# A change to a kernel

A Trainium2 kernel in raw Bass. Each change is traced through the code before it is run; then its result is given, and at the end why.

## The inputs

From the reference program:

~~~python
D_MODEL = 1024
BATCH = 1
SEQ = 256
DEPTH = 2
DEC_BATCH = 8
DEC_SEQ = 1
PAST_LEN = 2048
PAGE_SIZE = 128
SSD_HEADS = 16
SSD_HEAD_DIM = 64
SSD_INNER = SSD_HEADS * SSD_HEAD_DIM
SSD_GROUPS = 2
SSD_STATE = 128
SSD_CONV_DIM = SSD_INNER + 2 * SSD_GROUPS * SSD_STATE
CONV_WIDTH = 4
CHUNK = 128
LRU_HEADS = 16
LRU_BLOCK = 64
LRU_WIDTH = LRU_HEADS * LRU_BLOCK
LRU_C = 8.0
MIX_WIDTH = SSD_INNER + LRU_WIDTH
IN_WIDTH = SSD_INNER + SSD_CONV_DIM + SSD_HEADS + 2 * LRU_WIDTH
D_FF = 2816
N_EXPERTS = 8
TOP_K = 2
D_FF_EXPERT = 3584
N_DENSE = (DEPTH + 1) // 2
N_MOE = DEPTH // 2
EPS = 1e-6
kernel_name = "hymba_ssd_rglru_moe_step"
~~~

The reference program's inputs, by name, type and shape:

~~~text
x_prompt: float32 [1, 256, 1024]
x_sample: float32 [8, 1, 1024]
state_ssd: float32 [2, 8, 16, 64, 128]
state_ssd_conv: float32 [2, 8, 3, 1536]
state_lru: float32 [2, 8, 1024]
state_lru_conv: float32 [2, 8, 3, 1024]
ln_mix: float32 [2, 1024]
w_in: float32 [2, 1024, 4624]
ssd_conv_w: float32 [2, 4, 1536]
ssd_conv_b: float32 [2, 1536]
ssd_dt_bias: float32 [2, 16]
ssd_A_log: float32 [2, 16]
ssd_D: float32 [2, 16]
ssd_norm: float32 [2, 1024]
lru_conv_w: float32 [2, 4, 1024]
lru_conv_b: float32 [2, 1024]
lru_w_a: float32 [2, 16, 64, 64]
lru_b_a: float32 [2, 1024]
lru_w_x: float32 [2, 16, 64, 64]
lru_b_x: float32 [2, 1024]
lru_lambda: float32 [2, 1024]
lru_norm: float32 [2, 1024]
w_out: float32 [2, 2048, 1024]
ln_ffn: float32 [2, 1024]
ffn_w_gate: float32 [1, 1024, 2816]
ffn_w_up: float32 [1, 1024, 2816]
ffn_w_down: float32 [1, 2816, 1024]
moe_w_router: float32 [1, 1024, 8]
moe_w_gate: float32 [1, 8, 1024, 3584]
moe_w_up: float32 [1, 8, 1024, 3584]
moe_w_down: float32 [1, 8, 3584, 1024]
ln_final: float32 [1024]
~~~

## The kernel

This version passes the check below. Parts that the changes do not touch are left out, as marked.

~~~python
from contextlib import ExitStack
import concourse.bass as bass
from concourse import mybir
P = 128
F32 = mybir.dt.float32
I32 = mybir.dt.int32
ALU = mybir.AluOpType
ACT = mybir.ActivationFunctionType
AX = mybir.AxisListType
LAYERS = 2
D = 1024
KD = D // P
TP, NB = 256, 8
T = TP + NB
Q = 128
NC = TP // Q
HEADS, HD, GROUPS, NS = 16, 64, 2, 128
CW = 4
XBC = 1536 // P
XT = 1024 // P
IN_W = 4624
COL_Z, COL_XBC, COL_DT, COL_XL, COL_GATE = 0, 1024, 2560, 2576, 3600
FF = 2816
FT = FF // P
NE, FE = 8, 3584
STEPS = FE // 512
EPS = 1e-6
LRU_C = 8.0
BIG = 1e30
TINY = 1e-30
RING = 6
UNIT = 2048
SLOTS = P
SCATTERS = 7
PAR_LOADS = 2 * 17
SP, PE, ACTE, DVE = (mybir.EngineType.SP, mybir.EngineType.PE, mybir.EngineType.Activation, mybir.EngineType.DVE)
PASSES = 3
JOBS = NE * PASSES
PA = dict(ln_mix=0, conv_w=8, conv_b=56, ssd_norm=68, lru_norm=76, ln_ffn=84, b_a=92, b_x=100, lam=108)
PA_ROWS = 116
PB = dict(lconv_w=0, lconv_b=32, h0=40)
PB_ROWS = 104
PCOLS = PA_ROWS + PB_ROWS + 3 * 96 + 2 * 96
class BankPlan:
    def __init__(self):
        self.count = [0] * 8
        self.where = {}
    def add(self, bank, *name):
        assert name not in self.where, name
        self.where[name] = (bank, self.count[bank])
        self.count[bank] += 1
# ... lines 52 to 55 left out
    def tile(*name):
        pl.add((BA, BB)[tiles[0] % 2], *name)
        tiles[0] += 1
# ... lines 59 to 121 left out
PLAN, TILES = plan_fills()
def dense_units():
    units = []
    def proj(kind, w, l, col, m_tiles, k_parts, last):
        for m in range(0, m_tiles, 2):
            for k0, kn in k_parts:
                units.append((w, l, k0, kn, col + m * P, last(m + 1)))
    for l in range(LAYERS):
        whole = [(0, KD)]
        for kind, col, n in (("xbc", COL_XBC, XBC), ("xl", COL_XL, XT), ("z", COL_Z, XT), ("gate", COL_GATE, XT)):
            proj(kind, "w_in", l, col, n, whole, lambda m, kind=kind, l=l: (kind, l, m))
        proj("out", "w_out", l, 0, KD, [(0, 8), (8, 8)], lambda m, l=l: ("out", l, m))
        if l == 0:
            for m in range(0, FT, 2):
                units.append(("ffn_w_gate", 0, 0, KD, m * P, ("fg", m + 1)))
                units.append(("ffn_w_up", 0, 0, KD, m * P, ("fu", m + 1)))
            proj("fd", "ffn_w_down", 0, 0, KD, [(0, 8), (8, 8), (16, 6)], lambda m: ("fd", m))
    return units
UNITS = dense_units()
def unit_of(kind, l, m):
    last = {"fg": ("fg", m | 1), "fu": ("fu", m | 1), "fd": ("fd", m | 1)}.get(kind, (kind, l, m | 1))
    return [i for i, u in enumerate(UNITS) if u[5] == last]
def trunk(nc, a, o):
    with ExitStack() as ctx:
        def sb(name, shape, dt=F32):
            return ctx.enter_context(nc.sbuf_tensor(name, shape, dt))
        def sem(name):
            return ctx.enter_context(nc.semaphore(name))
        bank = [ctx.enter_context(nc.psum_tensor(f"bank{i}", [P, 512], F32)) for i in range(8)]
# ... lines 151 to 155 left out
        before = sb("before", [P, P])
# ... lines 157 to 167 left out
        decay8 = sb("decay8", [P, LAYERS, XT])
        ndecay8 = sb("ndecay8", [P, LAYERS, XT])
        w_dt = sb("w_dt", [P, KD, HEADS])
        gate_w = sb("gate_w", [P, 2, XT, P])
        wring = sb("wring", [P, RING, UNIT])
        xT = sb("xT", [P, KD, T])
        hn = sb("hn", [P, KD, T])
        rs = sb("rs", [P, 3, T])
        arena = sb("arena", [P, 27200])
        at = [0]
        def carve(*shape):
            n = 1
            for s in shape:
                n *= s
            ap = arena[:, at[0]:at[0] + n]
            at[0] += n
            names = "abcd"[:len(shape)]
            if len(shape) == 1:
                return ap
            return ap.rearrange(f"p ({' '.join(names)}) -> p {' '.join(names)}",
                                **{k: s for k, s in zip(names, shape)})
        raw_seg = at[0]
        raw = carve(XBC, T + 3)
        at[0] = raw_seg
# ... lines 192 to 195 left out
        at[0] = xlraw_at
        ig = carve(XT, T)
        at[0] = xlraw_at
        stf = carve(XT, NS)
        at[0] = xlraw_at + XT * (T + 3)
# ... lines 201 to 206 left out
        at[0] = ygl_at
# ... lines 208 to 212 left out
        at[0] = dtxe_at
# ... lines 214 to 216 left out
        at[0] = r_at
        crow = carve(XBC * P)
        at[0] = r_at + XT * T
        th_at = at[0]
        th = carve(XT, T)
        at[0] = th_at
        lrow = carve(XT * P)
        at[0] = th_at + XT * T
        sq = th
        states = carve(2, XT, NS)
        htf = carve(HEADS * HD)
        prod = htf.rearrange("p (m n) -> p m n", n=NS)
        mixer_end = at[0]
        at[0] = 0
        hid = carve(FT, T)
        silu_t = carve(2, T)
        at[0] = 0
        x_in = carve(3, D)
        par_in = carve(14, P)
        at[0] = 0
        hntok = carve(3, D)
        acc = carve(3, D)
        ysb = carve(D)
        xg = carve(2, 4, P)
        act_g = carve(2, 512)
        act_h = carve(2, 512)
        act_t = carve(2, 4, P)
        logit = carve(3, NE)
        cmp_a = carve(3, NE, NE)
        cmp_b = carve(3, NE, NE)
# ... lines 247 to 256 left out
        sct = carve(3, P)
        m1 = carve(3)
        gsum = carve(3)
        outt = carve(3, D)
        gfin = carve(D)
        ssum = carve(3)
        osc = carve(D)
        assert max(mixer_end, at[0]) <= 27200, (mixer_end, at[0])
        passes = sb("passes", [1, 2], I32)
        most = sb("most", [P, 2])
        dts = sb("dts", [HEADS, 6, T])
        DT, DTA, CUM, DEC, WDEC = 4, 5, 0, 1, 2
        sdt = sb("sdt", [HEADS, 2 * NB + 1])
        diag = sb("diag", [HEADS, HEADS])
        tok = sb("tok", [P, 7, HEADS])
        ecum = sb("ecum", [P, HEADS])
        hexp = sb("hexp", [P, XT, 2 * NB + 1])
        sdx = sb("sdx", [P, XT, NB])
        ysam = sb("ysam", [P, XT, NB])
        cs_t = sb("cs_t", [P, 2, XBC, NB])
        lam_t = sb("lam_t", [P, 4, LAYERS, XT])
        full = [sem(f"full{i}") for i in range(8)]
        evac = [sem(f"evac{i}") for i in range(8)]
        consts_ready = sem("consts_ready")
# ... lines 281 to 286 left out
        w_landed = [sem(f"w_landed{i}") for i in range(RING)]
        st_landed = [sem(f"st_landed{i}") for i in range(2)]
        st_stored = [sem(f"st_stored{i}") for i in range(2)]
        dve_step = sem("dve_step")
        act_step = sem("act_step")
# ... lines 292 to 328 left out
        hrows_out = sem("hrows_out")
# ... lines 330 to 337 left out
        selg_ready = sem("selg_ready")
        sct_zero = sem("sct_zero")
        down_done = sem("down_done")
        acc_done = sem("acc_done")
        picks_ready = sem("picks_ready")
        max_ready = sem("max_ready")
        lexp_ready = sem("lexp_ready")
# ... lines 345 to 354 left out
        def par_rows(i):
            return (PA_ROWS, PB_ROWS, 96, 96, 96, 96, 96)[i % 7]
        def st_view(t, l, b):
            return t[l, b].rearrange("(m h) p n -> (h p) m n", h=2)
        def fill(*name):
            return PLAN.where[name]
        w_view = {k: a[k].rearrange("l (k p) n -> l p k n", p=P)
                  for k in ("w_in", "w_out", "ffn_w_gate", "ffn_w_up", "ffn_w_down")}
        eg = a["moe_w_gate"].rearrange("a e (k p) n -> (a e) p k n", p=P)
        eu = a["moe_w_up"].rearrange("a e (k p) n -> (a e) p k n", p=P)
        ed = a["moe_w_down"].rearrange("a e (k p) n -> (a e) p k n", p=P)
        def col(l, table, name, i=0):
            base = 0 if table is PA else PA_ROWS
            c = base + table[name] + i
            return par[:, l, c:c + 1]
        def ssd_state_cols(l, k):
            c0 = PA_ROWS + PB_ROWS
            return par[:, l, c0:c0 + 288].rearrange("p (b k m) -> p k m b", b=NB, k=3)[:, k]
        def lru_state_cols(l, k):
            c0 = PA_ROWS + PB_ROWS + 288
            return par[:, l, c0:c0 + 192].rearrange("p (b k m) -> p k m b", b=NB, k=3)[:, k]
        moe0 = PLAN.count
        G_BANK, U_BANK, T_BANK, S_BANK = BA, BB, BN, Q0
        Y_BANKS, X_BANKS = (Q1, Q2), (Q3, Q4)
        block = ctx.enter_context(nc.Block())
        def slot_of_unit(i):
            return (i - len(UNITS)) % RING
        landed0 = [sum(slot_of_unit(i) == s for i in range(len(UNITS))) for s in range(RING)]
        @block.sync
        def _(sp):
            for i, (w, l, k0, kn, c, last) in enumerate(UNITS):
                if i >= RING:
                    b, n = fill(*UNITS[i - RING][5])
                    sp.wait_ge(full[b], n + 1)
                s = slot_of_unit(i)
                dst = wring[:, s, 0:kn * 256].rearrange("p (k n) -> p k n", k=kn)
                sp.dma_start(dst, w_view[w][l, :, k0:k0 + kn, c:c + 256]).then_inc(w_landed[s], 16)
            def load(slot, view, e, k0, kn, c, cn):
                dst = wring[:, slot, :].rearrange("p (k n) -> p k n", k=kn)
                src = view[bass.ds(e, 1), :, k0:k0 + kn, c:c + cn].rearrange("a p k n -> p (a k) n")
                sp.dma_start(dst, src).then_inc(w_landed[slot], 16)
            def load_gate(e, s):
                for i in range(2):
                    load(i, eg, e, 4 * i, 4, 512 * s, 512)
            def load_up(e, s):
                for i in range(2):
                    load(2 + i, eu, e, 4 * i, 4, 512 * s, 512)
            def load_down(e, s):
                for i in range(2):
                    load(4 + i, ed, e, 4 * s + 2 * i, 2, 0, D)
            def job(e, j, first):
                for s in range(STEPS + 1):
                    if s < STEPS:
                        if first and s == 0:
                            for i in range(2):
                                b, n = fill(*UNITS[len(UNITS) - RING + i][5])
                                sp.wait_ge(full[b], n + 1)
                            load_gate(e, s)
                            for i in range(2):
                                b, n = fill(*UNITS[len(UNITS) - RING + 2 + i][5])
                                sp.wait_ge(full[b], n + 1)
                            load_up(e, s)
                        else:
                            sp.wait_ge(full[G_BANK], moe0[G_BANK] + j * STEPS + s)
                            load_gate(e, s)
                            sp.wait_ge(full[U_BANK], moe0[U_BANK] + j * STEPS + s)
                            load_up(e, s)
                    if s > 0:
                        if first and s == 1:
                            b, n = fill(*UNITS[-1][5])
                            sp.wait_ge(full[b], n + 1)
                        else:
                            sp.wait_ge(down_done, j * STEPS + s - 1)
                        load_down(e, s - 1)
            job(0, 0, True)
            with sp.Fori(1, NE) as e:
                job(e, e, False)
            sp.wait_ge(passes_ready, 1)
            more = nc.values_load(passes[0:1, 0:1], engines=[SP], min_val=NE, max_val=JOBS)
            with nc.If(more > NE):
# ... lines 435 to 437 left out
            with nc.Else():
                sp.wait_ge(passes_ready, 1)
        @block.gpsimd
        def _(pool):
# ... lines 442 to 445 left out
            def rows(view, tile, r0, n):
                nonlocal np_loads
                pool.dma_start(par_in[r0:r0 + n, tile, :], view).then_inc(par_landed, 16)
                np_loads += 1
# ... lines 450 to 494 left out
            def load_states(l, b):
                pool.dma_start(states[:, b % 2, :, :], st_view(a["state_ssd"], l, b)
                               ).then_inc(st_landed[b % 2], 16)
# ... lines 498 to 559 left out
        def _(pe):
            def begin(*name):
                b, n = fill(*name)
                if n:
                    pe.wait_ge(evac[b], n)
                return bank[b]
            def done(ins, *name):
                ins.then_inc(full[fill(*name)[0]], 1)
            def evacuated(*name):
                b, n = fill(*name)
                pe.wait_ge(evac[b], n + 1)
            def mm(out, lhsT, rhs, start=True, stop=True):
                return nc.tensor.matmul(out, lhsT, rhs, start=start, stop=stop)
            def flip(out, in_):
                k = in_.shape[0]
                return nc.tensor.transpose(out, in_, ident[0:k, 0:k])
            def unit_landed(i):
                s = slot_of_unit(i)
                before_it = sum(slot_of_unit(x) == s for x in range(i))
                pe.wait_ge(w_landed[s], 16 * (before_it + 1))
# ... lines 580 to 594 left out
            def mean_square(name, weight, squares, ready):
                out = begin(*name)
                for i, s in enumerate(squares):
                    ready(i)
                    ins = mm(out[:, 0:T], weight, s, start=i == 0, stop=i == len(squares) - 1)
                done(ins, *name)
# ... lines 601 to 618 left out
                def normed(first, base):
                    return (lambda k: pe.wait_ge(hn_ready, base + k + 1)) if first else None
# ... lines 621 to 765 left out
            done(ins, "rank")
            def gather(bank_ready, filled):
                for i in range(2):
                    out = bank_ready(i)
                    for q in range(4):
                        d0 = (4 * i + q) * P
                        for t in range(3):
                            n = P if t < 2 else NB
                            ins = mm(out[:, q * P:(q + 1) * P], hntok[0:n, t, d0:d0 + P], sel_m[0:n, t, :],
                                     start=t == 0, stop=t == 2)
                    filled(ins, i)
            for t in range(3):
                for h in range(2):
                    evacuated("hntok", t, h)
            pe.wait_ge(selm_ready, 1)
            gather(lambda i: begin("gather", i), lambda ins, i: done(ins, "gather", i))
            def weights_landed(slot, loads):
                pe.wait_ge(w_landed[slot], 16 * (landed0[slot] + loads))
            def gate_or_up(b, slot, n):
                pe.wait_ge(evac[b], moe0[b] + n)
                for k in range(KD):
                    if k % 4 == 0:
                        weights_landed(slot + k // 4, n + 1)
                    w = wring[:, slot + k // 4, :].rearrange("p (k n) -> p k n", k=4)
                    ins = mm(bank[b][:, :], xg[:, k // 4, k % 4, :], w[:, k % 4, :],
                             start=k == 0, stop=k == KD - 1)
                ins.then_inc(full[b], 1)
            def transposes(s, n):
                pe.wait_ge(evac[U_BANK], moe0[U_BANK] + n + 1)
                pe.wait_ge(evac[T_BANK], moe0[T_BANK] + n)
                for i in range(4):
                    ins = flip(bank[T_BANK][:, i * P:(i + 1) * P], act_h[:, s % 2, i * P:(i + 1) * P])
                ins.then_inc(full[T_BANK], 1)
            def down(s, n):
                pe.wait_ge(evac[T_BANK], moe0[T_BANK] + n + 1)
                for k in range(4):
                    if k % 2 == 0:
                        weights_landed(4 + k // 2, n + 1)
                    w = wring[:, 4 + k // 2, :].rearrange("p (k n) -> p k n", k=2)
                    for h in range(2):
                        ins = mm(bank[Y_BANKS[h]][:, :], act_t[:, s % 2, k, :], w[:, k % 2, 512 * h:512 * h + 512],
                                 start=s == 0 and k == 0, stop=s == STEPS - 1 and k == 3)
                ins.then_inc(down_done, 1)
            def scatter(p, n):
                t, h = p // 2, p % 2
                rows = P if t < 2 else NB
                pe.wait_ge(evac[S_BANK], moe0[S_BANK] + n)
                mm(bank[S_BANK][0:rows, :], sct[:, t, 0:rows], ysb[:, 512 * h:512 * h + 512]
                   ).then_inc(full[S_BANK], 1)
            def job(j):
                for s in range(STEPS):
                    n = j * STEPS + s
                    if s == 0:
                        for b in X_BANKS:
                            pe.wait_ge(evac[b], moe0[b] + j)
                    gate_or_up(G_BANK, 0, n)
                    if s > 0:
                        transposes(s - 1, n - 1)
                    gate_or_up(U_BANK, 2, n)
                    if s == 1:
                        pe.wait_ge(ysb_ready, 2 * j + 1)
                    if s > 0:
                        down(s - 1, n - 1)
                        scatter(s - 1, j * SCATTERS + s - 1)
                transposes(STEPS - 1, j * STEPS + STEPS - 1)
                pe.wait_ge(selm_ready, j + 2)
                def ready(i):
                    b = X_BANKS[i]
                    pe.wait_ge(evac[b], moe0[b] + j)
                    return bank[b]
                gather(ready, lambda ins, i: ins.then_inc(full[X_BANKS[i]], 1))
                pe.wait_ge(selg_ready, j + 1)
                pe.wait_ge(evac[S_BANK], moe0[S_BANK] + j * SCATTERS + 6)
                for t in range(3):
                    n = P if t < 2 else NB
                    ins = flip(bank[S_BANK][:, t * P:t * P + n], sel_g[0:n, t, :])
                ins.then_inc(full[S_BANK], 1)
                down(STEPS - 1, j * STEPS + STEPS - 1)
            pe.wait_ge(sct_zero, 1)
            with pe.Fori(0, NE) as j:
                job(j)
# ... lines 847 to 857 left out
        def _(act):
            def filled(*name):
                b, n = fill(*name)
                act.wait_ge(full[b], n + 1)
                return bank[b]
            def evacd(ins, *name):
                ins.then_inc(evac[fill(*name)[0]], 1)
            def evacuated(*name):
                b, n = fill(*name)
                act.wait_ge(evac[b], n + 1)
            def f(out, in_, fn=ACT.Copy, **kw):
                return nc.scalar.activation(out, in_, fn, **kw)
            def rms(name, i):
                out = filled(*name)
                evacd(f(rs[:, i, :], out[:, 0:T], ACT.Sqrt, bias=eps[:, :]), *name)
# ... lines 873 to 882 left out
            for l in range(LAYERS):
# ... lines 884 to 953 left out
                act.wait_ge(ylru_ready, l + 1)
                f(rg[:, :, :], ygl[:, :, :], ACT.Square).then_inc(lsq_ready, 1)
                for g in range(GROUPS):
                    rms(("ssd_norm", l, g), g)
# ... lines 958 to 961 left out
                for m in range(KD):
                    evacuated("out", l, m)
                    f(sq[:, m], xT[:, m], ACT.Square).then_inc(sq_ready, 1)
                rms(("ln_ffn", l), 0)
                if l == 0:
                    for m in range(FT):
                        evacd(f(silu_t[:, m % 2, :], filled("fg", m)[:, 0:T], ACT.Silu), "fg", m)
                    for m in range(KD):
                        evacuated("fd", m)
                        f(sq[:, m], xT[:, m], ACT.Square).then_inc(sq_ready, 1)
            for t in range(3):
                n = P if t < 2 else NB
                for h in range(2):
                    evacd(f(acc[0:n, t, 512 * h:512 * h + 512], filled("xtokf", t, h)[0:n, :]), "xtokf", t, h)
            act.wait_ge(max_ready, 1)
            f(ex[:, :, :], ex[:, :, :], ACT.Exp).then_inc(lexp_ready, 1)
            def job(j):
                for s in range(STEPS + 1):
                    n = j * STEPS + s
                    if s < STEPS:
                        act.wait_ge(full[G_BANK], moe0[G_BANK] + n + 1)
                        f(act_g[:, s % 2, :], bank[G_BANK][:, :], ACT.Silu).then_inc(evac[G_BANK], 1)
                    if s > 0:
                        act.wait_ge(full[T_BANK], moe0[T_BANK] + n)
                        f(act_t[:, (s - 1) % 2].rearrange("p k n -> p (k n)"), bank[T_BANK][:, :]
                          ).then_inc(evac[T_BANK], 1)
                act.wait_ge(down_done, j * STEPS + STEPS)
                for h in range(2):
                    f(ysb[:, 512 * h:512 * h + 512], bank[Y_BANKS[h]][:, :]).then_inc(ysb_ready, 1)
            with act.Fori(0, NE) as j:
                job(j)
            act.wait_ge(passes_ready, 1)
            jobs = nc.values_load(passes[0:1, 0:1], engines=[ACTE], min_val=NE, max_val=JOBS)
            with nc.If(jobs > NE):
                with act.Fori(NE, JOBS) as j:
                    job(j)
            with nc.Else():
                act.wait_ge(passes_ready, 1)
            act.wait_ge(hrows_out, LAYERS * 32)
            for t in range(3):
                n = P if t < 2 else NB
                act.wait_ge(acc_done, 2 * t + 2)
                f(outt[0:n, t, :], acc[0:n, t, :], ACT.Square, accum_out=ssum[0:n, t:t + 1]).then_inc(act_step, 1)
                act.wait_ge(act_step, 2 * t + 1)
                f(ssum[0:n, t:t + 1], ssum[0:n, t:t + 1], ACT.Sqrt, scale=1.0 / D, bias=eps[0:n, :]
                  ).then_inc(act_step, 1)
        @block.vector
        def _(dve):
            steps = [0]
            V = nc.vector
            def link(ins):
                steps[0] += 1
                ins.then_inc(dve_step, 1)
                dve.wait_ge(dve_step, steps[0])
            def filled(*name):
                b, n = fill(*name)
                dve.wait_ge(full[b], n + 1)
                return bank[b]
            def evacd(ins, *name):
                ins.then_inc(evac[fill(*name)[0]], 1)
            def evacuated(*name):
                b, n = fill(*name)
                dve.wait_ge(evac[b], n + 1)
            def stt(out, in0, scalar, in1, op0=ALU.mult, op1=ALU.add):
                return V.scalar_tensor_tensor(out=out, in0=in0, scalar=scalar, in1=in1, op0=op0, op1=op1)
            def tt(out, in0, in1, op):
                return V.tensor_tensor(out, in0, in1, op)
            def over(ap, *shape):
                return ap.unsqueeze(len(ap.shape)).broadcast_to(list(ap.shape) + list(shape))
            def softplus_tail(u, w, lw):
                link(V.tensor_scalar(w, w, -1.0, TINY, ALU.add, ALU.add))
                link(V.reciprocal(w, w))
                link(stt(lw, lw, TINY, w, ALU.add, ALU.mult))
                link(tt(lw, lw, u, ALU.mult))
# ... lines 1036 to 1059 left out
            def normed(name, l, gain):
                evacuated(*name)
                link(V.reciprocal(rs[:, 0, :], rs[:, 0, :]))
                for k in range(KD):
                    stt(hn[:, k, :], xT[:, k, :], col(l, PA, gain, k), rs[:, 0, :], ALU.mult, ALU.mult
                        ).then_inc(hn_ready, 1)
            def conv(l, src, dst, table, w, b, tiles, m):
                link(V.tensor_scalar(dst[:, m, 0:TP], src[:, m, 0:TP], col(l, table, w, m), col(l, table, b, m),
                                     ALU.mult, ALU.add))
                for k in range(1, CW):
                    ins = stt(dst[:, m, 0:TP], src[:, m, k:k + TP], col(l, table, w, k * tiles + m), dst[:, m, 0:TP])
                    if k < CW - 1:
                        link(ins)
                ins.then_inc(conv_ready, 1)
            def conv_sample(l, src, dst, table, w, b, tiles, state):
                c0 = (0 if table is PA else PA_ROWS)
                cols = lambda name, i: par[:, l, c0 + table[name] + i:c0 + table[name] + i + tiles]
                t0, t1 = cs_t[:, 0, 0:tiles, :], cs_t[:, 1, 0:tiles, :]
                link(tt(t0, state(l, 0), over(cols(w, 0), NB), ALU.mult))
                for k in range(1, CW):
                    x = state(l, k) if k < CW - 1 else src[:, :, 3 + TP:3 + T]
                    link(tt(t1, x, over(cols(w, k * tiles), NB), ALU.mult))
                    link(tt(t0, t0, t1, ALU.add))
                tt(dst[:, :, TP:T], t0, over(cols(b, 0), NB), ALU.add).then_inc(conv_ready, 1)
# ... lines 1084 to 1255 left out
                    evacd(V.tensor_copy(hntok[0:n, t, 512 * h:512 * h + 512], filled("hntok", t, h)[0:n, :]),
                          "hntok", t, h)
# ... lines 1258 to 1281 left out
            dve.wait_ge(sct_zero, 1)
            def choose(j, first=False):
                for i, table in enumerate((slot_of, picked_of, gate_of)):
                    ins = V.tensor_copy(cur[:, i, :].unsqueeze(1), table[:, bass.ds(j, 1), :])
                ins.then_inc(cur_ready, 1)
                dve.wait_ge(cur_ready, j + 1)
                for t in range(3):
                    ins = V.tensor_scalar(sel_m[:, t, :], iota[:, :], cur[:, 0, t:t + 1], cur[:, 1, t:t + 1],
                                          ALU.is_equal, ALU.mult)
                ins.then_inc(selm_ready, 1)
            def gated(j):
                dve.wait_ge(selm_ready, j + 1)
                for t in range(3):
                    ins = V.tensor_scalar(sel_g[:, t, :], sel_m[:, t, :], cur[:, 2, t:t + 1], None, ALU.mult)
                ins.then_inc(selg_ready, 1)
            choose(0, True)
            gated(0)
            for i in range(2):
                evacd(V.tensor_copy(xg[:, i].rearrange("p k n -> p (k n)"), filled("gather", i)[:, :]), "gather", i)
            def add_back(p, n):
                t, h = p // 2, p % 2
                rows = P if t < 2 else NB
                dve.wait_ge(full[S_BANK], moe0[S_BANK] + n + 1)
                v = acc[0:rows, t, 512 * h:512 * h + 512]
                return tt(v, v, bank[S_BANK][0:rows, :], ALU.add)
            def job(j):
                for s in range(STEPS):
                    n = j * STEPS + s
                    dve.wait_ge(evac[G_BANK], moe0[G_BANK] + n + 1)
                    dve.wait_ge(full[U_BANK], moe0[U_BANK] + n + 1)
                    tt(act_h[:, s % 2, :], act_g[:, s % 2, :], bank[U_BANK][:, :], ALU.mult
                       ).then_inc(evac[U_BANK], 1)
                    if s > 0:
                        add_back(s - 1, j * SCATTERS + s - 1).then_inc(evac[S_BANK], 1)
                    if s == 3:
                        choose(j + 1)
                for i, b in enumerate(X_BANKS):
                    dve.wait_ge(full[b], moe0[b] + j + 1)
                    V.tensor_copy(xg[:, i].rearrange("p k n -> p (k n)"), bank[b][:, :]).then_inc(evac[b], 1)
                dve.wait_ge(full[S_BANK], moe0[S_BANK] + j * SCATTERS + 7)
                V.tensor_copy(sct[:, 0:2, :], bank[S_BANK][:, 0:2 * P].rearrange("p (t n) -> p t n", t=2))
                V.tensor_copy(sct[:, 2, 0:NB], bank[S_BANK][:, 2 * P:2 * P + NB]).then_inc(evac[S_BANK], 1)
                gated(j + 1)
            for t in range(3):
                for h in range(2):
                    evacuated("xtokf", t, h)
# ... lines 1328 to 1335 left out
            for p in range(6):
                add_back(p, jobs * SCATTERS + p).then_inc(acc_done, 1)
                if p < 5:
                    V.tensor_copy(scratch1[:, :], eps[:, :]).then_inc(evac[S_BANK], 1)
            dve.wait_ge(gfin_landed, 16)
            for t in range(3):
# ... lines 1342 to 1346 left out
_INS = ['x_prompt', 'x_sample', 'state_ssd', 'state_ssd_conv', 'state_lru', 'state_lru_conv', 'ln_mix', 'w_in',
# ... lines 1348 to 1350 left out
_OUTS = [(1, TP, D), (NB, 1, D), (LAYERS, 1, HEADS, HD, NS), (LAYERS, 1, 3, 1536), (LAYERS, 1, D),
         (LAYERS, 1, 3, D), (LAYERS, NB, HEADS, HD, NS), (LAYERS, NB, 3, 1536), (LAYERS, NB, D), (LAYERS, NB, 3, D)]
def kernel(**inputs):
# ... lines 1354 to 1357 left out
    arrays, ins, outs = {}, {}, []
    for name in _INS:
        v = _np.ascontiguousarray(inputs[name])
        arrays[f"in_{name}"] = v
        ins[name] = nc.dram_tensor(f"in_{name}", v.shape, mybir.dt.from_np(v.dtype), kind="ExternalInput").ap()
    for i, shape in enumerate(_OUTS):
        outs.append(nc.dram_tensor(f"out_{i}", shape, F32, kind="ExternalOutput").ap())
# ... lines 1365 to 1368 left out
~~~

## The check

Each version is built for the chip and then run in the instruction-level simulator with its race detector on. The run must end, and the outputs must be finite and agree with the reference within bounds. A version can fail by a data race, a semaphore race, a deadlock, NaN or inf, wrong values, a read of memory that it has not written, or a refusal by the build. The simulator fills memory that was never written with NaN and refuses most reads of bytes that still belong to an earlier tile. The race detector takes semaphore waits and drains, with what follows from them, as order. Queue order serves between TensorE's matmuls and transposes, except in the row-tile case below; on another engine it does not order a compute instruction's write after an earlier compute instruction's read, whatever the distance. It also counts as data races, when nothing orders them, two engines on one PSUM bank and 32-partition quadrant, reads included; two matmuls from different row tiles of one tiling mode into one bank and quadrant; and two Pool instructions in which different Q7 cores both read or both write the same 16 partitions, the cores being counted from each operand's start partition. A wait on an engine's compute instruction covers its earlier compute instructions. Most reads of SBUF or PSUM bytes last written under another tensor's name are refused, padding included.

## Change 1, to the kernel above

~~~diff
--- before.py
+++ after.py
@@ -3,6 +3,7 @@
 from concourse import mybir
 P = 128
 F32 = mybir.dt.float32
+F32R = mybir.dt.float32r
 I32 = mybir.dt.int32
 ALU = mybir.AluOpType
 ACT = mybir.ActivationFunctionType
@@ -30,6 +31,7 @@
 TINY = 1e-30
 RING = 6
 UNIT = 2048
+SPLITS = 3
 SLOTS = P
 SCATTERS = 7
 PAR_LOADS = 2 * 17
@@ -138,6 +140,17 @@
             proj("fd", "ffn_w_down", 0, 0, KD, [(0, 8), (8, 8), (16, 6)], lambda m: ("fd", m))
     return units
 UNITS = dense_units()
+def expert_stream():
+    out = []
+    for s in range(STEPS + 1):
+        if s < STEPS:
+            out += [("g", s, 0), ("g", s, 1), ("u", s, 0), ("u", s, 1)]
+        if s > 0:
+            out += [("d", s - 1, 0), ("d", s - 1, 1)]
+    return out
+STREAM = expert_stream()
+PER_JOB = len(STREAM)
+assert PER_JOB % RING == 0 and PER_JOB % SPLITS == 0
 def unit_of(kind, l, m):
     last = {"fg": ("fg", m | 1), "fu": ("fu", m | 1), "fd": ("fd", m | 1)}.get(kind, (kind, l, m | 1))
     return [i for i, u in enumerate(UNITS) if u[5] == last]
@@ -168,18 +181,33 @@
         decay8 = sb("decay8", [P, LAYERS, XT])
         ndecay8 = sb("ndecay8", [P, LAYERS, XT])
         w_dt = sb("w_dt", [P, KD, HEADS])
-        gate_w = sb("gate_w", [P, 2, XT, P])
         wring = sb("wring", [P, RING, UNIT])
-        xT = sb("xT", [P, KD, T])
-        hn = sb("hn", [P, KD, T])
         rs = sb("rs", [P, 3, T])
-        arena = sb("arena", [P, 27200])
+        passes = sb("passes", [1, 2], I32)
+        most = sb("most", [P, 2])
+        dts = sb("dts", [HEADS, 6, T])
+        DT, DTA, CUM, DEC, WDEC = 4, 5, 0, 1, 2
+        sdt = sb("sdt", [HEADS, 2 * NB + 1])
+        diag = sb("diag", [HEADS, HEADS])
+        tok = sb("tok", [P, 7, HEADS])
+        ecum = sb("ecum", [P, HEADS])
+        hexp = sb("hexp", [P, XT, 2 * NB + 1])
+        sdx = sb("sdx", [P, XT, NB])
+        ysam = sb("ysam", [P, XT, NB])
+        cs_t = sb("cs_t", [P, 2, XBC, NB])
+        lam_t = sb("lam_t", [P, 4, LAYERS, XT])
+        mixer_ctx = ExitStack()
+        arena = mixer_ctx.enter_context(nc.sbuf_tensor("arena", [P, 27200], F32))
+        hn = mixer_ctx.enter_context(nc.sbuf_tensor("hn", [P, KD, T], F32))
+        gate_w = mixer_ctx.enter_context(nc.sbuf_tensor("gate_w", [P, 2, XT, P], F32))
+        xT = mixer_ctx.enter_context(nc.sbuf_tensor("xT", [P, KD, T], F32))
         at = [0]
+        space = [arena]
         def carve(*shape):
             n = 1
             for s in shape:
                 n *= s
-            ap = arena[:, at[0]:at[0] + n]
+            ap = space[0][:, at[0]:at[0] + n]
             at[0] += n
             names = "abcd"[:len(shape)]
             if len(shape) == 1:
@@ -226,21 +254,22 @@
         states = carve(2, XT, NS)
         htf = carve(HEADS * HD)
         prod = htf.rearrange("p (m n) -> p m n", n=NS)
-        mixer_end = at[0]
+        assert at[0] <= 27200, at[0]
         at[0] = 0
         hid = carve(FT, T)
         silu_t = carve(2, T)
         at[0] = 0
         x_in = carve(3, D)
         par_in = carve(14, P)
+        mixer_ctx.close()
+        moe_arena = sb("moe_arena", [P, 13300])
+        space[0] = moe_arena
         at[0] = 0
         hntok = carve(3, D)
         acc = carve(3, D)
         ysb = carve(D)
-        xg = carve(2, 4, P)
         act_g = carve(2, 512)
         act_h = carve(2, 512)
-        act_t = carve(2, 4, P)
         logit = carve(3, NE)
         cmp_a = carve(3, NE, NE)
         cmp_b = carve(3, NE, NE)
@@ -257,24 +286,14 @@
         sct = carve(3, P)
         m1 = carve(3)
         gsum = carve(3)
-        outt = carve(3, D)
+        outt = hntok
         gfin = carve(D)
         ssum = carve(3)
-        osc = carve(D)
-        assert max(mixer_end, at[0]) <= 27200, (mixer_end, at[0])
-        passes = sb("passes", [1, 2], I32)
-        most = sb("most", [P, 2])
-        dts = sb("dts", [HEADS, 6, T])
-        DT, DTA, CUM, DEC, WDEC = 4, 5, 0, 1, 2
-        sdt = sb("sdt", [HEADS, 2 * NB + 1])
-        diag = sb("diag", [HEADS, HEADS])
-        tok = sb("tok", [P, 7, HEADS])
-        ecum = sb("ecum", [P, HEADS])
-        hexp = sb("hexp", [P, XT, 2 * NB + 1])
-        sdx = sb("sdx", [P, XT, NB])
-        ysam = sb("ysam", [P, XT, NB])
-        cs_t = sb("cs_t", [P, 2, XBC, NB])
-        lam_t = sb("lam_t", [P, 4, LAYERS, XT])
+        square_t = carve(D)
+        assert at[0] <= 13300, at[0]
+        xg_hi, xg_lo = (sb(n, [P, 2, 4 * P], F32R) for n in ("xg_hi", "xg_lo"))
+        at_hi, at_lo = (sb(n, [P, 2, 4 * P], F32R) for n in ("at_hi", "at_lo"))
+        w_hi, w_lo = (sb(n, [P, SPLITS, UNIT], F32R) for n in ("w_hi", "w_lo"))
         full = [sem(f"full{i}") for i in range(8)]
         evac = [sem(f"evac{i}") for i in range(8)]
         consts_ready = sem("consts_ready")
@@ -338,6 +357,11 @@
         selg_ready = sem("selg_ready")
         sct_zero = sem("sct_zero")
         down_done = sem("down_done")
+        split_used = sem("split_used")
+        hi_ready = sem("hi_ready")
+        lo_ready = sem("lo_ready")
+        at_hi_ready = sem("at_hi_ready")
+        xg_hi_ready = sem("xg_hi_ready")
         acc_done = sem("acc_done")
         picks_ready = sem("picks_ready")
         max_ready = sem("max_ready")
@@ -393,39 +417,17 @@
                 dst = wring[:, slot, :].rearrange("p (k n) -> p k n", k=kn)
                 src = view[bass.ds(e, 1), :, k0:k0 + kn, c:c + cn].rearrange("a p k n -> p (a k) n")
                 sp.dma_start(dst, src).then_inc(w_landed[slot], 16)
-            def load_gate(e, s):
-                for i in range(2):
-                    load(i, eg, e, 4 * i, 4, 512 * s, 512)
-            def load_up(e, s):
-                for i in range(2):
-                    load(2 + i, eu, e, 4 * i, 4, 512 * s, 512)
-            def load_down(e, s):
-                for i in range(2):
-                    load(4 + i, ed, e, 4 * s + 2 * i, 2, 0, D)
             def job(e, j, first):
-                for s in range(STEPS + 1):
-                    if s < STEPS:
-                        if first and s == 0:
-                            for i in range(2):
-                                b, n = fill(*UNITS[len(UNITS) - RING + i][5])
-                                sp.wait_ge(full[b], n + 1)
-                            load_gate(e, s)
-                            for i in range(2):
-                                b, n = fill(*UNITS[len(UNITS) - RING + 2 + i][5])
-                                sp.wait_ge(full[b], n + 1)
-                            load_up(e, s)
-                        else:
-                            sp.wait_ge(full[G_BANK], moe0[G_BANK] + j * STEPS + s)
-                            load_gate(e, s)
-                            sp.wait_ge(full[U_BANK], moe0[U_BANK] + j * STEPS + s)
-                            load_up(e, s)
-                    if s > 0:
-                        if first and s == 1:
-                            b, n = fill(*UNITS[-1][5])
-                            sp.wait_ge(full[b], n + 1)
-                        else:
-                            sp.wait_ge(down_done, j * STEPS + s - 1)
-                        load_down(e, s - 1)
+                for p, (mat, s, h) in enumerate(STREAM):
+                    if first and p < RING:
+                        b, n = fill(*UNITS[len(UNITS) - RING + p][5])
+                        sp.wait_ge(full[b], n + 1)
+                    else:
+                        sp.wait_ge(lo_ready, j * PER_JOB + p - RING + 1)
+                    if mat == "d":
+                        load(p % RING, ed, e, 4 * s + 2 * h, 2, 0, D)
+                    else:
+                        load(p % RING, eg if mat == "g" else eu, e, 4 * h, 4, 512 * s, 512)
             job(0, 0, True)
             with sp.Fori(1, NE) as e:
                 job(e, e, False)
@@ -779,32 +781,37 @@
                     evacuated("hntok", t, h)
             pe.wait_ge(selm_ready, 1)
             gather(lambda i: begin("gather", i), lambda ins, i: done(ins, "gather", i))
-            def weights_landed(slot, loads):
-                pe.wait_ge(w_landed[slot], 16 * (landed0[slot] + loads))
-            def gate_or_up(b, slot, n):
+            def product(out, a_hi, a_lo, slot, cols, start, stop):
+                for i, (x, w) in enumerate(((a_hi, w_hi), (a_lo, w_hi), (a_hi, w_lo))):
+                    ins = mm(out, x, w[:, slot, cols], start=start and i == 0, stop=stop and i == 2)
+                return ins
+            def gate_or_up(b, j, p, n):
                 pe.wait_ge(evac[b], moe0[b] + n)
-                for k in range(KD):
-                    if k % 4 == 0:
-                        weights_landed(slot + k // 4, n + 1)
-                    w = wring[:, slot + k // 4, :].rearrange("p (k n) -> p k n", k=4)
-                    ins = mm(bank[b][:, :], xg[:, k // 4, k % 4, :], w[:, k % 4, :],
-                             start=k == 0, stop=k == KD - 1)
-                ins.then_inc(full[b], 1)
+                for h in range(2):
+                    pe.wait_ge(lo_ready, j * PER_JOB + p + h + 1)
+                    for k in range(4):
+                        c = slice(k * P, (k + 1) * P)
+                        ins = product(bank[b][:, :], xg_hi[:, h, c], xg_lo[:, h, c], (p + h) % SPLITS,
+                                      slice(512 * k, 512 * k + 512), h == 0 and k == 0, h == 1 and k == 3)
+                    ins.then_inc(split_used if h == 0 else full[b], 1)
             def transposes(s, n):
                 pe.wait_ge(evac[U_BANK], moe0[U_BANK] + n + 1)
                 pe.wait_ge(evac[T_BANK], moe0[T_BANK] + n)
                 for i in range(4):
                     ins = flip(bank[T_BANK][:, i * P:(i + 1) * P], act_h[:, s % 2, i * P:(i + 1) * P])
                 ins.then_inc(full[T_BANK], 1)
-            def down(s, n):
+            def down(s, j, p, n):
                 pe.wait_ge(evac[T_BANK], moe0[T_BANK] + n + 1)
                 for k in range(4):
                     if k % 2 == 0:
-                        weights_landed(4 + k // 2, n + 1)
-                    w = wring[:, 4 + k // 2, :].rearrange("p (k n) -> p k n", k=2)
+                        pe.wait_ge(lo_ready, j * PER_JOB + p + k // 2 + 1)
+                    c = slice(k * P, (k + 1) * P)
                     for h in range(2):
-                        ins = mm(bank[Y_BANKS[h]][:, :], act_t[:, s % 2, k, :], w[:, k % 2, 512 * h:512 * h + 512],
-                                 start=s == 0 and k == 0, stop=s == STEPS - 1 and k == 3)
+                        ins = product(bank[Y_BANKS[h]][:, :], at_hi[:, s % 2, c], at_lo[:, s % 2, c],
+                                      (p + k // 2) % SPLITS, slice(1024 * (k % 2) + 512 * h, 1024 * (k % 2) + 512 * h + 512),
+                                      s == 0 and k == 0, s == STEPS - 1 and k == 3)
+                    if k == 1:
+                        ins.then_inc(split_used, 1)
                 ins.then_inc(down_done, 1)
             def scatter(p, n):
                 t, h = p // 2, p % 2
@@ -818,14 +825,14 @@
                     if s == 0:
                         for b in X_BANKS:
                             pe.wait_ge(evac[b], moe0[b] + j)
-                    gate_or_up(G_BANK, 0, n)
+                    gate_or_up(G_BANK, j, STREAM.index(("g", s, 0)), n)
                     if s > 0:
                         transposes(s - 1, n - 1)
-                    gate_or_up(U_BANK, 2, n)
+                    gate_or_up(U_BANK, j, STREAM.index(("u", s, 0)), n)
                     if s == 1:
                         pe.wait_ge(ysb_ready, 2 * j + 1)
                     if s > 0:
-                        down(s - 1, n - 1)
+                        down(s - 1, j, STREAM.index(("d", s - 1, 0)), n - 1)
                         scatter(s - 1, j * SCATTERS + s - 1)
                 transposes(STEPS - 1, j * STEPS + STEPS - 1)
                 pe.wait_ge(selm_ready, j + 2)
@@ -840,7 +847,7 @@
                     n = P if t < 2 else NB
                     ins = flip(bank[S_BANK][:, t * P:t * P + n], sel_g[0:n, t, :])
                 ins.then_inc(full[S_BANK], 1)
-                down(STEPS - 1, j * STEPS + STEPS - 1)
+                down(STEPS - 1, j, STREAM.index(("d", STEPS - 1, 0)), j * STEPS + STEPS - 1)
             pe.wait_ge(sct_zero, 1)
             with pe.Fori(0, NE) as j:
                 job(j)
@@ -969,26 +976,66 @@
                     for m in range(KD):
                         evacuated("fd", m)
                         f(sq[:, m], xT[:, m], ACT.Square).then_inc(sq_ready, 1)
+            def high_part(i):
+                return f(xg_hi[:, i], bank[X_BANKS[i]][:, :]).then_inc(xg_hi_ready, 1)
             for t in range(3):
                 n = P if t < 2 else NB
                 for h in range(2):
                     evacd(f(acc[0:n, t, 512 * h:512 * h + 512], filled("xtokf", t, h)[0:n, :]), "xtokf", t, h)
             act.wait_ge(max_ready, 1)
             f(ex[:, :, :], ex[:, :, :], ACT.Exp).then_inc(lexp_ready, 1)
-            def job(j):
-                for s in range(STEPS + 1):
+            for i in range(2):
+                filled("gather", i)
+                high_part(i)
+            def used(j, p):
+                if p < 0:
+                    j, p = j - 1, p + PER_JOB
+                mat, s, h = STREAM[p]
+                n = j * STEPS + s + 1
+                if h == 0:
+                    act.wait_ge(split_used, j * (PER_JOB // 2) + p // 2 + 1)
+                elif mat == "d":
+                    act.wait_ge(down_done, n)
+                else:
+                    b = G_BANK if mat == "g" else U_BANK
+                    act.wait_ge(full[b], moe0[b] + n)
+            def split(j, p, first=False):
+                if not first:
+                    used(j, p - SPLITS)
+                slot = p % RING
+                act.wait_ge(w_landed[slot], 16 * (landed0[slot] + j * (PER_JOB // RING) + p // RING + 1))
+                f(w_hi[:, p % SPLITS, :], wring[:, slot, :]).then_inc(hi_ready, 1)
+            def job(j, first_split=0):
+                for p in range(PER_JOB + SPLITS):
+                    if p < PER_JOB:
+                        if p >= first_split:
+                            split(j, p)
+                    else:
+                        used(j, p - SPLITS)
+                    if p < SPLITS:
+                        continue
+                    mat, s, h = STREAM[p - SPLITS]
                     n = j * STEPS + s
-                    if s < STEPS:
-                        act.wait_ge(full[G_BANK], moe0[G_BANK] + n + 1)
+                    if (mat, h) == ("g", 1):
+                        if s > 0:
+                            act.wait_ge(full[T_BANK], moe0[T_BANK] + n)
+                            f(at_hi[:, (s - 1) % 2], bank[T_BANK][:, :]).then_inc(at_hi_ready, 1)
                         f(act_g[:, s % 2, :], bank[G_BANK][:, :], ACT.Silu).then_inc(evac[G_BANK], 1)
-                    if s > 0:
-                        act.wait_ge(full[T_BANK], moe0[T_BANK] + n)
-                        f(act_t[:, (s - 1) % 2].rearrange("p k n -> p (k n)"), bank[T_BANK][:, :]
-                          ).then_inc(evac[T_BANK], 1)
-                act.wait_ge(down_done, j * STEPS + STEPS)
+                    if (mat, s, h) == ("d", STEPS - 2, 1):
+                        act.wait_ge(full[T_BANK], moe0[T_BANK] + n + 2)
+                        f(at_hi[:, (STEPS - 1) % 2], bank[T_BANK][:, :]).then_inc(at_hi_ready, 1)
+                        for i, b in enumerate(X_BANKS):
+                            act.wait_ge(full[b], moe0[b] + j + 1)
+                            high_part(i)
                 for h in range(2):
                     f(ysb[:, 512 * h:512 * h + 512], bank[Y_BANKS[h]][:, :]).then_inc(ysb_ready, 1)
-            with act.Fori(0, NE) as j:
+            act.wait_ge(hrows_out, LAYERS * 32)
+            for q in range(2):
+                act.wait_ge(st_stored[q], LAYERS * 64)
+            for p in range(SPLITS):
+                split(0, p, first=True)
+            job(0, first_split=SPLITS)
+            with act.Fori(1, NE) as j:
                 job(j)
             act.wait_ge(passes_ready, 1)
             jobs = nc.values_load(passes[0:1, 0:1], engines=[ACTE], min_val=NE, max_val=JOBS)
@@ -997,11 +1044,10 @@
                     job(j)
             with nc.Else():
                 act.wait_ge(passes_ready, 1)
-            act.wait_ge(hrows_out, LAYERS * 32)
             for t in range(3):
                 n = P if t < 2 else NB
                 act.wait_ge(acc_done, 2 * t + 2)
-                f(outt[0:n, t, :], acc[0:n, t, :], ACT.Square, accum_out=ssum[0:n, t:t + 1]).then_inc(act_step, 1)
+                f(square_t[0:n, :], acc[0:n, t, :], ACT.Square, accum_out=ssum[0:n, t:t + 1]).then_inc(act_step, 1)
                 act.wait_ge(act_step, 2 * t + 1)
                 f(ssum[0:n, t:t + 1], ssum[0:n, t:t + 1], ACT.Sqrt, scale=1.0 / D, bias=eps[0:n, :]
                   ).then_inc(act_step, 1)
@@ -1297,31 +1343,53 @@
             choose(0, True)
             gated(0)
             for i in range(2):
-                evacd(V.tensor_copy(xg[:, i].rearrange("p k n -> p (k n)"), filled("gather", i)[:, :]), "gather", i)
+                dve.wait_ge(xg_hi_ready, i + 1)
+                evacd(tt(xg_lo[:, i], filled("gather", i)[:, :], xg_hi[:, i].bitcast(F32), ALU.subtract), "gather", i)
             def add_back(p, n):
                 t, h = p // 2, p % 2
                 rows = P if t < 2 else NB
                 dve.wait_ge(full[S_BANK], moe0[S_BANK] + n + 1)
                 v = acc[0:rows, t, 512 * h:512 * h + 512]
                 return tt(v, v, bank[S_BANK][0:rows, :], ALU.add)
+            def split(j, p):
+                dve.wait_ge(hi_ready, j * PER_JOB + p + 1)
+                tt(w_lo[:, p % SPLITS, :], wring[:, p % RING, :], w_hi[:, p % SPLITS, :].bitcast(F32), ALU.subtract
+                   ).then_inc(lo_ready, 1)
+            def low_part(s, n):
+                dve.wait_ge(at_hi_ready, n + 1)
+                tt(at_lo[:, s % 2], bank[T_BANK][:, :], at_hi[:, s % 2].bitcast(F32), ALU.subtract
+                   ).then_inc(evac[T_BANK], 1)
             def job(j):
-                for s in range(STEPS):
+                for p in range(PER_JOB + SPLITS):
+                    if p < PER_JOB:
+                        split(j, p)
+                    if p < SPLITS:
+                        continue
+                    mat, s, h = STREAM[p - SPLITS]
                     n = j * STEPS + s
-                    dve.wait_ge(evac[G_BANK], moe0[G_BANK] + n + 1)
-                    dve.wait_ge(full[U_BANK], moe0[U_BANK] + n + 1)
-                    tt(act_h[:, s % 2, :], act_g[:, s % 2, :], bank[U_BANK][:, :], ALU.mult
-                       ).then_inc(evac[U_BANK], 1)
-                    if s > 0:
-                        add_back(s - 1, j * SCATTERS + s - 1).then_inc(evac[S_BANK], 1)
-                    if s == 3:
+                    if (mat, h) == ("g", 1) and s > 0:
+                        low_part(s - 1, n - 1)
+                    if (mat, h) == ("u", 1):
+                        dve.wait_ge(evac[G_BANK], moe0[G_BANK] + n + 1)
+                        dve.wait_ge(full[U_BANK], moe0[U_BANK] + n + 1)
+                        tt(act_h[:, s % 2, :], act_g[:, s % 2, :], bank[U_BANK][:, :], ALU.mult
+                           ).then_inc(evac[U_BANK], 1)
+                    if (mat, h) == ("d", 1) and s < STEPS - 1:
+                        add_back(s, j * SCATTERS + s).then_inc(evac[S_BANK], 1)
+                    if (mat, s, h) == ("d", 2, 1):
                         choose(j + 1)
-                for i, b in enumerate(X_BANKS):
-                    dve.wait_ge(full[b], moe0[b] + j + 1)
-                    V.tensor_copy(xg[:, i].rearrange("p k n -> p (k n)"), bank[b][:, :]).then_inc(evac[b], 1)
-                dve.wait_ge(full[S_BANK], moe0[S_BANK] + j * SCATTERS + 7)
-                V.tensor_copy(sct[:, 0:2, :], bank[S_BANK][:, 0:2 * P].rearrange("p (t n) -> p t n", t=2))
-                V.tensor_copy(sct[:, 2, 0:NB], bank[S_BANK][:, 2 * P:2 * P + NB]).then_inc(evac[S_BANK], 1)
-                gated(j + 1)
+                    if (mat, s, h) == ("d", STEPS - 2, 1):
+                        low_part(STEPS - 1, n + 1)
+                        for i, b in enumerate(X_BANKS):
+                            dve.wait_ge(xg_hi_ready, 2 * j + 2 + i + 1)
+                            tt(xg_lo[:, i], bank[b][:, :], xg_hi[:, i].bitcast(F32), ALU.subtract
+                               ).then_inc(evac[b], 1)
+                        dve.wait_ge(full[S_BANK], moe0[S_BANK] + j * SCATTERS + 7)
+                        V.tensor_copy(sct[:, 0:2, :], bank[S_BANK][:, 0:2 * P].rearrange("p (t n) -> p t n", t=2))
+                        V.tensor_copy(sct[:, 2, 0:NB], bank[S_BANK][:, 2 * P:2 * P + NB]).then_inc(evac[S_BANK], 1)
+                        gated(j + 1)
+            for q in range(2):
+                dve.wait_ge(st_stored[q], LAYERS * 64)
             for t in range(3):
                 for h in range(2):
                     evacuated("xtokf", t, h)
~~~

### Trace

1. Hunks in order.
   - F32R, SPLITS=3 and STREAM (PER_JOB) are added.
   - The small tensors move ahead of `arena`, and `arena`, `hn`, `gate_w`, `xT` go into `mixer_ctx`, which closes. `moe_arena` of 13300 floats and `xg_*`, `at_*`, `w_*` are allocated after it.
   - `outt` becomes `hntok`; `osc`, `xg`, `act_t` go; `square_t` comes.
   - Five semaphores are added: `split_used`, `hi_ready`, `lo_ready`, `at_hi_ready`, `xg_hi_ready`.
   - SP loads in STREAM order, gated by `lo_ready`.
   - PE does three F32R matmuls per product.
   - ACT makes the high parts, and its `hrows_out` wait moves earlier.
   - DVE makes the low parts and has new `st_stored` waits.

2. Space. Mixer side: 108800 + 8448 + 8192 + 8448 = 133888 bytes. Expert side: 53200 + 4·4096 + 2·24576 = 118736. The peak is the mixer's, which existed before, so SBUF does not grow. If allocation stacks in program order, in floats from the base: `moe_arena` 0-13300, `xg_hi` to 14328, `xg_lo` to 15352, `at_hi` to 16376, `at_lo` to 17400, `w_hi` to 23544, `w_lo` to 29688. `hn` is 27200-29312 and `gate_w` begins at 29312, so `w_lo` covers `hn` and part of `gate_w`. `xT` begins at 31360 and is not covered, so the late `xtokf` reads of it are safe.

3. STREAM. s=0 gives p 0-3; each s from 1 to 6 gives six, p 4-39; the last down is 40, 41. PER_JOB is 42, divisible by 6 and 3. Load p of job j enters slot p%6 and waits `lo_ready` ≥ 42j+p-5, that is, the DVE subtraction of p-6 is done. ACT read that slot earlier, and DVE waited `hi_ready` for it. For p<6 of job 0 the wait is on the dense unit at len-6+p, whose slot is p. `landed0[slot] + 7j + p//6 + 1` counts the loads rightly.

4. Is a split slot overwritten early? Before `w_hi[p%3]` is written, ACT calls `used(j, p-3)`. For h=0 it waits `split_used` ≥ 21j + p//2 + 1. PE increments once per pair, at gate or up h=0 and at down k=1, in the order g(s), u(s), d(s-1), the order of STREAM. For h=1 it waits `full` or `down_done` of that step. At p=5, `used(0,2)` waits `split_used` ≥ 2, the up of s=0. DVE's `w_lo` write waits `hi_ready`, so it follows the same PE use. At j=1, p=0, `used` looks at p=39 of job 0, already met in the previous job's tail. Both halves are covered.

5. Can the lookahead of three lock? At p=7, ACT and DVE have split p=7 and handle STREAM[4], (g,1,0), which does nothing. At p=8 they handle (g,1,1). ACT waits `full[T_BANK]` for transposes(0), which PE issues after g(1). That needs act_h of s=0, made at (u,0,1) when p was 6. ACT then writes `at_hi`; DVE's low_part follows and frees T. PE's u(1) needs splits 6 and 7, already made. down(0) needs splits 8 and 9; split 9 needs only use 6. No circular wait.

6. Tail. At p=42 ACT waits `used(j,39)` and then T count j·7+7. PE passes down(5), scatter(5) and transposes(6) beforehand, and transposes(6) needs DVE's act_h at (u,6,1), p=40. The gather needs `selm_ready` ≥ j+2, given by `choose` at (d,2,1). ACT then makes `xg_hi` and DVE makes `at_lo` and `xg_lo`. DVE waits S count 7, which PE's flips provide before down(6). ACT's last `used(j,41)` waits down_done 7j+7, which needs low_part(6) and splits 40, 41. All exist.

7. `xg_hi`, `at_hi` and `act_g` reuse. ACT overwrites `xg_hi` after `full[U_BANK]` of s=6, the last reader. The initial fill makes `xg_hi_ready` 2; job j waits 2j+3 and 2j+4. `at_hi[(s-1)%2]` was last read by down(s-3), earlier on PE than g(s), whose `full` was waited. `act_g[s%2]` follows full T of s-1, hence DVE's read of s-2. `xg_lo` is protected from PE's old reads through `xg_hi_ready`.

8. PSUM. ACT and DVE both read X and T banks, but DVE waits the ACT semaphore and only DVE increments `evac`. PE writes again only after `evac`. Y banks: ACT reads after down_done, and the next job's down(0) follows `ysb_ready` ≥ 2j+1. The new `high_part` reads `bank[X_BANKS[i]]` beside `filled("gather", i)`; plan_fills is partly left out. PE's s=0 waits on `evac` of X_BANKS for job 0, which only make sense if the first gather sits there.

9. Legality. F32R operands are written as F32R by ACT and DVE, and each matmul has both sides F32R, 128 columns stationary and 512 moving, fp32 out: one bank, as the Trainium skill's PSUM page requires. Each DVE subtract takes one PSUM input at most, the limit that page gives. Groups: start on the first k only, stop on the last, with one open group in each bank. Numerically, hi·hi + lo·hi + hi·lo drops only lo·lo, so precision stays close to fp32.

10. Readers of the old `arena` bytes. `w_hi` and `w_lo` wait `hrows_out` 64 and `st_stored` 128 on each queue. 128 is right: four of the eight sample states per queue and layer, 16 each, over two layers. ACT waits both before its first split, and DVE waits `st_stored` also before job. But `high_part` writes `xg_hi` (13304-14328), and DVE writes `xg_lo`, before the `hrows_out` wait. Does the hrows source lie there? Earlier the same wait stood before `outt`, whose old range was roughly this one. The carve of that buffer and its DMA are left out, so no collision can be shown. The remaining crow and lrow stores are equally unseen; lrow shares `th`, already rewritten as `sq`.

11. Bytes under a new name. `hntok` and `sct` parts that PE reads are limited to n rows or written by DVE. `outt = hntok` is overwritten at the end, after DVE has waited on the last gather. `ssum` and `square_t` are written on 0:n before reading. `ex[:, :, :]` is read by Exp in all partitions; its writer is left out, and tile 2 has only 8 true rows, so a dependence on stale `arena` bytes is possible but not visible. Whether left-out lines name `osc` is likewise unseen.

12. Weighing. Every printed count closes, the ring and split pipelines have no cycle, and reuse is ordered by waits. Residual risk: first the early `xg_hi` write against the hrows DMA (a race), then stale padding under `moe_arena` (a refused read). Neither is shown by printed lines. The riskiest new access whose order is visible is the `w_lo` write over the old mixer bytes, closed by `dve.wait_ge(st_stored[q], LAYERS * 64)` with `hi_ready` behind ACT's `hrows_out` wait. The forecast is a pass.

Verdict before the run: it passes the check (chance of passing: 64 in 100).

### Result

The version passed the check.

## Why change 1 passed

A near version failed with a data race:

~~~text
RaceCondition: Single-core race (core 0)
WRITE(w_lo) without proper synchronization with prior op READ(arena) that updates st_stored0 to 128, but this WRITE only waited on st_stored0 >= 112. The prior op is SDMA packets on SWDGE queue 0 (qPoolDynamic) engines 0,1,2,3,4,5,6,7,8,9,10,11,12,13,14,15 (#94 on engine 0).
Prior Instruction I-1323 :  PL DMACopy wait:S[evac2]>=20 out=[dt.float32@out_6_set+1835008:[[128, 128], [16384, 8], [1, 128]]] in=[dt.float32@arena_set+24056:[[27200, 128], [128, 8], [1, 128]]] queue=qPoolDynamic mode=Copy oob_is_err=True cce_op=AluOpType.bypass single_packet=False ant_dge_precooked=False  update:S[st_stored0]+=16
[cut]
~~~

From that version to this one:

~~~diff
--- before.py
+++ after.py
@@ -1030,4 +1030,7 @@
                 for h in range(2):
                     f(ysb[:, 512 * h:512 * h + 512], bank[Y_BANKS[h]][:, :]).then_inc(ysb_ready, 1)
+            act.wait_ge(hrows_out, LAYERS * 32)
+            for q in range(2):
+                act.wait_ge(st_stored[q], LAYERS * 64)
             for p in range(SPLITS):
                 split(0, p, first=True)
@@ -1042,5 +1045,4 @@
             with nc.Else():
                 act.wait_ge(passes_ready, 1)
-            act.wait_ge(hrows_out, LAYERS * 32)
             for t in range(3):
                 n = P if t < 2 else NB
@@ -1387,4 +1389,6 @@
                         V.tensor_copy(sct[:, 2, 0:NB], bank[S_BANK][:, 2 * P:2 * P + NB]).then_inc(evac[S_BANK], 1)
                         gated(j + 1)
+            for q in range(2):
+                dve.wait_ge(st_stored[q], LAYERS * 64)
             for t in range(3):
                 for h in range(2):
~~~

The place where it could most easily break is the reuse of old mixer bytes. `mixer_ctx.close()` frees `arena`, `hn`, `gate_w` and `xT`, and the new `w_hi` and `w_lo` take addresses that the mixer used, while Pool DMAs may still be storing the sample states out of `arena`.

The message names that pair: `WRITE(w_lo)` against `READ(arena)` by I-1323, a store to `out_6` that brings `st_stored0` to 128, where the write was covered only for `st_stored0 >= 112`. One store's 16 was missing.

The rule is in the stated check and the message: on an engine other than TensorE, a write must be ordered after the earlier read of the same bytes by a semaphore wait or a drain, with what follows from them. The Trainium skill's DMA page adds that only the full 16 of a DMA means all its data landed.

The passing version has `act.wait_ge(st_stored[q], LAYERS * 64)` before ACT's first `split`, and the same wait on DVE before its job. Each of the two semaphores gets four stores of 16 in a layer, so 64 a layer and 128 in all: the last store is covered. ACT's `hrows_out` wait moved up in the same edit. The message names no `hrows_out` pair, so what that wait prevents there is not run.

DVE's `w_lo` write also waits `hi_ready`, which ACT raises after its waits.

On a chip. No chip run of this version is shown, and a pass in the simulator leaves that open.

The trace in hindsight. The forecast was right. Step 10 decided it, with its recount of 128 per semaphore (it says queue), and step 12 named the `w_lo` write, the very access of the near version's race.

Step 2's count of the expert side is right. Each of the four buffers has 2·512 floats, 4096 bytes, so 53200 + 16384 + 49152 = 118736: the sum stands. 

Steps 8, 10 and 11 rested on left-out lines: the gather's bank, the hrows source, the writer of `ex`. The pass settles, for the simulator, that `high_part` writing `xg_hi` before the `hrows_out` wait makes no reported race, and that no read of stale padding is refused.

To carry over. When freed SBUF is given to new tensors, check that each first writer is ordered, by its own wait or through another engine's, after the final count of every DMA still reading the bytes it overwrites, the last store included.
